# Two-layer trunk: retention and mLSTM, dense FFN, HGRN, mixture of experts

A Trainium2 kernel in raw Bass, and a series of changes to it. Each change is traced through the code, then its result is given.

The kernel programs five engines by hand inside one block, with named semaphores as the only order between them; SBUF regions of one `arena` are reused by later phases at printed column offsets. Dense phases pass results through eight PSUM banks with `filled` and `emptied` counts, weights stream through `RING` and `DRING` slots, and per-unit states go through the three slots of `ST`. The expert loop runs 8, 16 or 24 rounds: the tensor engine gathers tokens with `SE`, runs 11 chunks of gate/up, transpose and down matmuls, and scatters `Y` back with `STE`, while the scalar and vector engines work on each chunk in turn. Every wait in that loop is a per-round total times `it` plus a fixed offset: the position in the round and what was counted before the loop. By the PSUM page of the Trainium skill, matmuls complete in program order, the scalar and vector queues are strict FIFO, and an increment attached to an engine instruction fires on its completion.

## The inputs

The reference program's inputs, by name, type and shape:

~~~text
x_prompt: float32 [1, 256, 1024]
x_sample: float32 [8, 8, 1024]
state_ret: float32 [1, 8, 4, 128, 128]
state_mlstm_c: float32 [1, 8, 4, 128, 128]
state_mlstm_n: float32 [1, 8, 4, 128]
state_mlstm_m: float32 [1, 8, 4]
state_conv: float32 [1, 8, 3, 1024]
state_hgrn: float32 [1, 8, 8, 128, 128]
ln_mix: float32 [2, 1024]
ln_ffn: float32 [2, 1024]
ln_final: float32 [1024]
w_in_ab: float32 [1, 1024, 4104]
b_gates_ab: float32 [1, 8]
conv_w_ab: float32 [1, 4, 1024]
conv_b_ab: float32 [1, 1024]
ret_gn: float32 [1, 512]
ml_gn: float32 [1, 512]
w_out_ab: float32 [1, 1024, 1024]
w_in_c: float32 [1, 1024, 4096]
hg_lower: float32 [2, 1024]
hg_gn: float32 [1, 1024]
w_out_c: float32 [1, 1024, 1024]
w_ffn_gate: float32 [1, 1024, 2816]
w_ffn_up: float32 [1, 1024, 2816]
w_ffn_down: float32 [1, 2816, 1024]
w_router: float32 [1, 1024, 8]
b_router: float32 [1, 8]
w_moe_gate: float32 [1, 8, 1024, 2816]
w_moe_up: float32 [1, 8, 1024, 2816]
w_moe_down: float32 [1, 8, 2816, 1024]
~~~

## The kernel

This version passes the check below. Parts that the changes do not touch are left out, as marked.

~~~python
import math
from contextlib import ExitStack
import numpy as np
import concourse.bass as bass
from concourse import mybir
F32 = mybir.dt.float32
I32 = mybir.dt.int32
ALU = mybir.AluOpType
ACT = mybir.ActivationFunctionType
AX = mybir.AxisListType
P = 128
D = 1024
KD = D // P
TP = 256
NB, TS = 8, 8
SMP = NB * TS
NT = TP + SMP
BLK = [(0, 128), (128, 128), (256, 64)]
H4 = 4
HG = 8
DH = 128
FF = 2816
FT = FF // P
NE = 8
PAST = 2048
EPS = 1e-6
NCONV = 4
XW = 3 + TP + NB * (3 + TS)
CW = XW - 3
SX = 3 + TP
FC = 256
NFC = FF // FC
RING = 3
SLOT = 4096
NST = 3
DRING = 3
CAP = 128
BIG = 1024.0
GAMMA = [1.0 - 2.0 ** (-5.0 - h) for h in range(H4)]
CONST = {}
# ... lines 41 to 47 left out
NCONST = _at
PRM = {}
# ... lines 50 to 54 left out
NPRM = _at
def constants():
    c = np.zeros((P, NCONST), np.float32)
    def put(name, value):
        a, w = CONST[name]
        value = np.asarray(value, np.float64).reshape(len(value), w)
        c[:len(value), a:a + w] = value.astype(np.float32)
# ... lines 62 to 69 left out
    pos = np.concatenate([np.arange(TP), PAST + np.tile(np.arange(TS), NB)]).astype(np.float32)
# ... lines 71 to 97 left out
    put("reset", np.tile(np.where(start, 0.0, 1.0), (P, 1)))
    put("minrow", np.tile(np.where(start, -3e38, 3e38), (P, 1)))
# ... lines 100 to 109 left out
    put("slots", np.tile(np.arange(CAP), (P, 1)))
    put("tri", s < p[None, :])
    e = np.arange(NE)
    put("tie", np.tile((e[None, :] < e[:, None]).reshape(1, 64), (P, 1)))
    put("eps", np.full((P, 1), EPS))
    return c
def trunk_kernel(nc, A, O):
    with ExitStack() as ctx:
        def sb(name, shape, dt=F32):
            return ctx.enter_context(nc.sbuf_tensor(name, shape, dt))
        sems = {}
        def S(name):
            if name not in sems:
                sems[name] = ctx.enter_context(nc.semaphore(name))
            return sems[name]
        banks = [ctx.enter_context(nc.psum_tensor(f"bank{i}", [P, 512], F32)) for i in range(8)]
# ... lines 126 to 137 left out
        def C(name, rows=P):
            a, w = CONST[name]
            return cst[0:rows, a:a + w]
        def prow(name, k):
            return prm[:, PRM[name] + k:PRM[name] + k + 1]
        ident = C("ident")
        ones = C("ones")
        def region(at, *shape):
            n = math.prod(shape)
            v = arena[:, at:at + n]
            if len(shape) == 1:
                return v
            if len(shape) == 2:
                return v.rearrange("p (a b) -> p a b", b=shape[1])
            return v.rearrange("p (a b c) -> p a b c", b=shape[1], c=shape[2])
        Q = region(0, KD, NT)
        K = region(2560, KD, NT)
        G = region(5120, KD, NT)
        V = region(7680, 3, D)
        ST = region(10752, NST, NB, DH)
        KN = region(13824, 2, 3, DH)
        VX = region(14592, NB, DH)
        XC = region(15616, KD, XW)
        CV = region(18392, KD, CW)
        PB = region(21168, 2, 448)
        OR = region(22064, KD, NT)
        WB = region(24624, 448)
        EM = region(25072, 2, NT)
        ROW = region(25712, 3, NT)
        RS = region(15616, KD, NT)
        SQ = region(18392, 2, NT)
        ROT = region(22064, H4, NT)
        CUM = region(15616, KD, NT)
        LV = [region(18176, KD, NT), region(20736, KD, NT)]
        PH = region(23296, HG, 448)
        OH = region(20736, KD, NT)
        XN = region(0, 3, D)
        PN = region(3072, P)
        CN = region(3200, D)
        NN = region(4224, P)
        CT = region(24624, KD, 27)
        CO = arena[0:27, 19152:19152 + D]
        FT_A = region(0, FT, NT)
        SG = region(7040, 2, NT)
        SQF = region(7680, KD, NT)
        HN = region(0, 3, D)
        XG = region(3072, KD, CAP)
        Y = region(4096, D)
        AN = region(5120, 2, FC)
        AT = region(5632, 2, FC)
        SL = region(6144, 2, FC)
        STE = region(6656, NT)
        SE = region(6976, 3, CAP)
        SGE = region(7360, 3, CAP)
        WD = region(10752, DRING, 2048)
        YN = region(15616, 3, D)
        SRC = small[:, 0:24].rearrange("p (c r h) -> p c r h", c=3, r=2)
        NS0 = small[:, 24:56]
        NRAW = small[:, 56:92].rearrange("p (h n) -> p h n", n=9)
        NOUT = small[:, 92:128]
        LB = small[:, 128:136]
        OMLB = small[:, 136:144]
        LBT = small[:, 144:168].rearrange("p (a b) -> p a b", b=8)
        QE = small[:, 168:296].rearrange("p (a b) -> p a b", b=SMP)
        WPS = small[:, 296:424].rearrange("p (a b) -> p a b", b=SMP)
        rows = sb("rows", [H4, 6, NT])
        I_R, B_R, SRC_R, NGM_R, MT_R, WE_R = [rows[:, i, :] for i in range(6)]
        Z_R, L_R, T_R = [ROW[0:H4, i, :] for i in range(3)]
        wprow = sb("wprow", [H4, SMP])
        SPO = sb("SPO", [P, 2, DH])
        ES = C("decay")[:, 0:HG * SMP].rearrange("p (h n) -> p h n", n=SMP)
        NTO = region(24624 + 0, P)[0:36]
        LG = region(8192, 3, NE)
        CMP = region(8216, 3, 64)
        CM2 = region(8408, 3, 64)
        SELM = region(8600, 3, NE)
        GATE = region(8624, 3, NE)
        RANK = region(8648, 3, NE)
        V1 = sb("V1", [P, 3])
        RND = sb("RND", [P, 4])
        NIT = sb("NIT", [1, 1], I32)
        rsq = sb("rsq", [P, NT])
        MDEC = sb("MDEC", [P, 2, NB])
# ... lines 221 to 228 left out
        AB_ORDER = [4, 5, 6, 0, 1, 2, 3, 7]
        C_ORDER = [2, 3, 0, 1, 4, 5, 6, 7]
        plan = ([("ab", c) for c in AB_ORDER] + [("oab", c) for c in range(2)] + [("ffn", c) for c in range(NFC)]
                + [("fd", c) for c in range(KD)] + [("c", c) for c in C_ORDER] + [("oc", c) for c in range(2)])
        NDENSE = len(plan)
# ... lines 234 to 236 left out
        d_uses = [len(range(s, NFC, DRING)) for s in range(DRING)]
        last_dense = [max(range(s, NDENSE, RING)) for s in range(RING)]
        w_landed = [S(f"weights_landed_{s}") for s in range(RING)]
        d_landed = [S(f"down_landed_{s}") for s in range(DRING)]
        def chunk_view(key):
            n = place[key]
            slot = slots[n % RING]
            if key[0] == "fd":
                return slot[:, 0:FT * P].rearrange("p (k n) -> p k n", n=P)
            return slot.rearrange("p (k n) -> p k n", n=512)
        filled = {"act": S("filled_for_act"), "dve": S("filled_for_dve")}
        emptied = {"act": S("emptied_by_act"), "dve": S("emptied_by_dve")}
        count = {"act": 0, "dve": 0}
        ticket = {}
        chunk_read = {}
        def bank_of(kind, n):
            return banks[(0 if kind == "act" else 4) + n % 4]
        def after_fill(eng, name):
            kind, n = ticket[name]
            eng.wait_ge(filled[kind], n + 1)
        def after_empty(eng, name):
            kind, n = ticket[name]
            eng.wait_ge(emptied[kind], n + 1)
        def halves(X, j):
            m = 1 << j
            if j >= 3:
                w = X[:, :, 0:TP]
                if j == 7:
                    return w[:, :, 0:P], w[:, :, P:TP], w[:, :, P - 1:P]
                w = w.rearrange("p h (n m) -> p h n m", m=2 * m)
                return w[:, :, :, 0:m], w[:, :, :, m:2 * m], w[:, :, :, m - 1:m]
            w = X.rearrange("p h (n m) -> p (h n) m", m=2 * m)
            return w[:, :, 0:m], w[:, :, m:2 * m], w[:, :, m - 1:m]
        block = ctx.enter_context(nc.Block())
        @block.tensor
        def _(pe):
            mm = nc.tensor.matmul
            def open_bank(kind):
                n = count[kind]
                if n >= 4:
                    pe.wait_ge(emptied[kind], n - 3)
                return bank_of(kind, n)
            def close_bank(kind, ins, name):
                assert name not in ticket
                ticket[name] = (kind, count[kind])
                count[kind] += 1
                ins.then_inc(filled[kind], 1)
            def need_chunk(key):
                n = place[key]
                pe.wait_ge(w_landed[n % RING], 32 * (n // RING + 1))
                return chunk_view(key)
            def read_chunk(key, kind, name):
                chunk_read[place[key]] = (kind, ticket[name][1])
            def gemm_tile(w, cols, src, kind, name, ks, ready=None):
                b = open_bank(kind)
                for k in range(ks):
                    if ready is not None:
                        pe.wait_ge(S(ready), k + 1)
                    ins = mm(b[:, 0:NT], w[:, k, cols:cols + P], src[:, k, :], start=(k == 0), stop=(k == ks - 1))
                close_bank(kind, ins, name)
            def token_tiles(w, key, tag):
                for i, (t0, tn) in enumerate(BLK):
                    b = open_bank("dve")
                    for k in range(KD):
                        ins = mm(b[0:tn, :], hT[:, k, t0:t0 + tn], w[:, k, :], start=(k == 0), stop=(k == KD - 1))
                    close_bank("dve", ins, (tag, i))
                read_chunk(key, "dve", (tag, 2))
            def rms(tag):
                b = open_bank("act")
                for k in range(KD):
                    pe.wait_ge(S(tag + "_squares"), k + 1)
                    ins = mm(b[:, 0:NT], C("inv_d"), SQF[:, k, :], start=(k == 0), stop=(k == KD - 1))
                close_bank("act", ins, (tag, "ms"))
# ... lines 310 to 371 left out
            def scores(u):
                b = open_bank("dve")
                mm(b[:, 0:TP], K[:, u, 0:P], Q[:, u, 0:TP], start=True, stop=True)
                mm(b[:, TP:TP + P], K[:, u, P:TP], Q[:, u, P:TP], start=True, stop=True)
                ins = mm(b[0:SMP, 384:448], K[:, u, TP:NT], Q[:, u, TP:NT], start=True, stop=True)
                close_bank("dve", ins, ("sc", 0, u))
            def turn_keys(layer, u):
                b = open_bank("act")
                for i, (t0, tn) in enumerate(BLK):
                    ins = nc.tensor.transpose(b[0:tn, i * P:(i + 1) * P], K[:, u, t0:t0 + tn], ident)
                close_bank("act", ins, ("kn", layer, u))
            def weigh(b, left, probs, right, states):
                mm(b[:, 0:TP], left(0), probs[:, 0:TP], start=True, stop=False, skip_group_check=True)
                mm(b[:, P:TP], left(1), probs[:, TP:TP + P], start=False, stop=False, skip_group_check=True)
                ins = mm(b[:, TP:NT], left(2), probs[0:SMP, 384:448], start=False, stop=False, skip_group_check=True)
                if states is None:
                    return mm(b[:, TP:NT], ones, right, start=False, stop=True, skip_group_check=True)
                for s in range(NB):
                    ins = mm(b[:, TP + s * TS:TP + (s + 1) * TS], states[:, s, :], right[:, s * TS:(s + 1) * TS],
                             start=False, stop=(s == NB - 1), skip_group_check=True)
                return ins
            def outputs(layer, u, probs, probs_ready, right):
                values = lambda i: V[0:BLK[i][1], i, u * DH:(u + 1) * DH]
                probs_ready()
                pe.wait_ge(S(f"qe{layer}"), u + 1)
                pe.wait_ge(S(f"state_in_{layer}_{u % NST}"), 16 * (u // NST + 1))
                b = open_bank("dve")
                ins = weigh(b, values, probs, right, ST[:, u % NST])
                close_bank("dve", ins, ("num", layer, u))
                if layer == 0 and u >= H4:
                    b = open_bank("dve")
                    pe.wait_ge(S("qn"), u - H4 + 1)
                    ins = weigh(b, lambda i: ones[0:BLK[i][1], :], probs, WPS[:, u % 2, :], None)
                    close_bank("dve", ins, ("den", u))
            def state(layer, u):
# ... lines 407 to 450 left out
            def projection_out(kind):
                for c in range(2):
                    w = need_chunk((kind, c))
                    for m in range(4):
                        gemm_tile(w, m * P, hT, "dve", (kind, 4 * c + m), KD)
                    read_chunk((kind, c), "dve", (kind, 4 * c + 3))
# ... lines 457 to 492 left out
            for j in range(7, -1, -1):
                L = LV[j % 2]
                pe.wait_ge(S("level_k"), 8 - j)
                pe.wait_ge(S("level_q"), 8 - j)
                if j == 7:
# ... lines 498 to 554 left out
            def gather():
                for g in range(2):
                    for m in range(4):
                        for i, (t0, tn) in enumerate(BLK):
                            at = (4 * g + m) * P
                            ins = mm(banks[6 + g][:, m * CAP:(m + 1) * CAP], HN[0:tn, i, at:at + P], SE[0:tn, i, :],
                                     start=(i == 0), stop=(i == 2))
                    ins.then_inc(S("misc_full"), 1)
            pe.wait_ge(S("rounds_known"), 1)
            rounds = pe.value_load(NIT[0:1, 0:1], min_val=NE, max_val=3 * NE)
            pe.wait_ge(S("sel_ready"), 1)
            gather()
            with pe.Fori(0, rounds) as it:
                def gate_up(c):
                    s = c % RING
                    pe.wait_ge(w_landed[s], it * (32 * gu_uses[s]) + 32 * (dense_uses[s] + c // RING + 1))
                    if c >= 2:
                        pe.wait_ge(S("a_ready"), it * NFC + c - 1)
                    if c == 0:
                        pe.wait_ge(S("misc_done"), it * 10 + 2)
                    w = slots[s].rearrange("p (k n) -> p k n", n=512)
                    for k in range(KD):
                        ins = mm(banks[c % 2][:, :], XG[:, k, :], w[:, k, :], start=(k == 0), stop=(k == KD - 1))
                    ins.then_inc(S("gu_full"), 1)
                def turn(c):
                    pe.wait_ge(S("a_ready"), it * NFC + c + 1)
                    t = c if c < NFC - 1 else NFC
                    if c >= 2:
                        pe.wait_ge(S("t_copied"), it * 12 + t - 1)
                    for j in range(2):
                        ins = nc.tensor.transpose(banks[4 + t % 2][:, j * P:(j + 1) * P], AN[:, c % 2, j * P:(j + 1) * P],
                                                  ident)
                    ins.then_inc(S("t_full"), 1)
                def turn_selection():
                    t = NFC - 1
                    pe.wait_ge(S("t_copied"), it * 12 + t - 1)
                    for i, (t0, tn) in enumerate(BLK):
                        ins = nc.tensor.transpose(banks[4 + t % 2][:, t0:t0 + tn], SGE[0:tn, i, :], ident[0:tn, 0:tn])
                    ins.then_inc(S("t_full"), 1)
                def down(c):
                    s = c % DRING
                    pe.wait_ge(d_landed[s], it * (16 * d_uses[s]) + 16 * (c // DRING + 1))
                    t = c if c < NFC - 1 else NFC
                    pe.wait_ge(S("t_copied"), it * 12 + t + 1)
                    w = WD[:, s, :].rearrange("p (j n) -> p j n", n=D)
                    for j in range(2):
                        for g in range(2):
                            ins = mm(banks[2 + g][:, :], AT[:, c % 2, j * P:(j + 1) * P], w[:, j, g * 512:(g + 1) * 512],
                                     start=(c == 0 and j == 0), stop=(c == NFC - 1 and j == 1))
                    ins.then_inc(S("down_done"), 1)
                for c in range(NFC):
                    gate_up(c)
                    if c >= 1:
                        turn(c - 1)
                    if c >= 2:
                        down(c - 2)
                pe.wait_ge(S("sel_ready"), it + 2)
                pe.wait_ge(S("misc_done"), it * 10 + 2)
                gather()
                turn_selection()
                turn(NFC - 1)
                down(NFC - 2)
                down(NFC - 1)
                pe.wait_ge(S("y_copied"), it + 1)
                for m in range(KD):
                    pe.wait_ge(S("misc_done"), it * 10 + m + 3)
                    ins = mm(banks[6 + m % 2][:, 0:NT], Y[:, m * P:(m + 1) * P], STE, start=True, stop=True)
                    ins.then_inc(S("misc_full"), 1)
# ... lines 623 to 631 left out
        def _(sp):
# ... lines 633 to 659 left out
            def load_gate_up(e, c):
                v = slots[c % RING].rearrange("p (k n) -> p k n", n=512)
                sem = w_landed[c % RING]
                for part, w in enumerate((wg, wu)):
                    src = w[:, bass.ds(e, 1), :, c * FC:(c + 1) * FC].rearrange("p o k n -> p (o k) n")
                    sp.dma_start(v[:, :, part * FC:(part + 1) * FC], src).then_inc(sem, 16)
            def load_down(e, c):
                src = wd[:, bass.ds(e, 1), 2 * c:2 * c + 2, :].rearrange("p o k n -> p (o k) n")
                sp.dma_start(WD[:, c % DRING, :].rearrange("p (j n) -> p j n", n=D), src).then_inc(
                    d_landed[c % DRING], 16)
            def load_expert(e, done):
                for c in range(NFC + 2):
# ... lines 672 to 682 left out
                    if d >= 0:
                        if d == 0 and done is None:
                            for s in range(NST):
                                sp.wait_ge(S(f"state_out_{s}"), 16 * len(range(s, KD, NST)) * 2)
                        if d >= DRING:
                            sp.wait_ge(S("down_done"), d - DRING + 1 if done is None else done + (d - DRING + 1))
                        elif done is not None:
                            before = max(range(d, NFC, DRING))
                            sp.wait_ge(S("down_done"), done + (before + 1 - NFC))
                        load_down(e, d)
            load_expert(0, None)
# ... lines 694 to 707 left out
        def _(act):
            tick = {"n": 0}
            act_step = S("act_step")
            def step(ins):
                tick["n"] += 1
                ins.then_inc(act_step, 1)
                return tick["n"]
            def take(name):
                after_fill(act, name)
                kind, n = ticket[name]
                assert kind == "act"
                return bank_of("act", n)
            def free(ins):
                ins.then_inc(emptied["act"], 1)
# ... lines 722 to 738 left out
            def squares(tag, ready):
                for k in range(KD):
                    ready(k)
                    fn(SQF[:, k, :], xT[:, k, :], ACT.Square).then_inc(S(tag + "_squares"), 1)
            def root(tag):
                b = take((tag, "ms"))
                free(fn(RSQ, b[:, 0:NT], ACT.Sqrt, bias=C("eps")))
            RSQ = rsq[:, :]
# ... lines 747 to 797 left out
            after_empty(act, ("conv_out", 1))
            act.dma_start(O["conv_p"][0, 0], CO[0:3, :]).then_inc(S("stores"), 16)
            act.dma_start(O["conv_s"][0].rearrange("b j c -> (b j) c"), CO[3:27, :]).then_inc(S("stores"), 16)
            def keys(layer, u, scale):
                b = take(("kn", layer, u))
                for i, (t0, tn) in enumerate(BLK):
                    dst, src = KN[0:tn, u % 2, i, :], b[0:tn, i * P:(i + 1) * P]
                    ins = fn(dst, src, ACT.Copy) if scale is None else fn(dst, src, ACT.Copy, scale=scale(i, tn))
                free(ins)
# ... lines 807 to 838 left out
            after_empty(act, "n_out")
            act.dma_start(O["mn_s"][0].rearrange("b h k -> (b h) k"), NTO[0:32, :]).then_inc(S("stores"), 16)
            act.dma_start(O["mn_p"][0, 0], NTO[32:36, :]).then_inc(S("stores"), 16)
            act.dma_start(O["mm_s"][0].rearrange("b h -> h b"),
                          MT_R[:, TP:NT].rearrange("h (b t) -> h b t", t=TS)[:, :, TS - 1:TS].rearrange("h b o -> h (b o)"),
                          allow_slow_non_contiguous=True).then_inc(S("stores"), 16)
            act.dma_start(O["mm_p"][0].rearrange("b h -> h b"), MT_R[:, TP - 1:TP],
                          allow_slow_non_contiguous=True).then_inc(S("stores"), 16)
            def head_norm(dst, tag):
                for u in range(KD + 1):
                    if u < KD:
                        b = take((tag, "cen", u))
                        if u >= 2:
                            after_fill(act, (tag, "var", u - 2))
                        fn(dst[:, u, :], b[:, 0:NT], ACT.Copy)
                        free(fn(SQ[:, u % 2, :], b[:, 0:NT], ACT.Square))
                    if u > 0:
                        free(fn(RS[:, u - 1, :], take((tag, "var", u - 1))[:, 0:NT], ACT.Sqrt, bias=C("eps")))
# ... lines 857 to 879 left out
            for h in range(HG):
                act.wait_ge(S("forget"), h + 1)
                fn(LV[1][:, h, :], LV[1][:, h, :], ACT.Ln).then_inc(S("forget_ln"), 1)
            for j in range(7, -1, -1):
                act.wait_ge(S("level_diff"), 8 - j)
                L = LV[j % 2]
                cols = slice(0, TP) if j >= 3 else slice(0, NT)
                fn(L[:, :, cols], L[:, :, cols], ACT.Exp).then_inc(S("level_exp"), 1)
            act.wait_ge(S("end_diff"), 1)
            fn(LV[0][:, :, :], LV[0][:, :, :], ACT.Exp).then_inc(S("end_exp"), 1)
            fn(ES[:, :, :], CUM[:, :, TP:NT], ACT.Exp).then_inc(S("end_exp"), 1)
            for u in range(HG + 1):
# ... lines 892 to 899 left out
                for g in range(2):
                    free(fn(HN[0:tn, i, g * 512:(g + 1) * 512], take(("hn", i, g))[0:tn, :], ACT.Copy))
            act.wait_ge(S("router_diff"), 1)
            fn(GATE[:, :, :], GATE[:, :, :], ACT.Exp).then_inc(S("router_exp"), 1)
            act.wait_ge(S("rounds_known"), 1)
            rounds = act.value_load(NIT[0:1, 0:1], min_val=NE, max_val=3 * NE)
            with act.Fori(0, rounds) as it:
                def silu(c):
                    act.wait_ge(S("gu_full"), it * NFC + c + 1)
                    if c >= 2:
                        act.wait_ge(S("a_ready"), it * NFC + c - 1)
                    fn(SL[:, c % 2, :], banks[c % 2][:, 0:FC], ACT.Silu).then_inc(S("silu_done"), 1)
                def turned(c):
                    t = c if c < NFC - 1 else NFC
                    act.wait_ge(S("t_full"), it * 12 + t + 1)
                    if c >= 2:
                        act.wait_ge(S("down_done"), it * NFC + c - 1)
                    fn(AT[:, c % 2, :], banks[4 + t % 2][:, 0:FC], ACT.Copy).then_inc(S("t_copied"), 1)
                silu(0)
                for c in range(1, NFC):
                    silu(c)
                    turned(c - 1)
                act.wait_ge(S("t_full"), it * 12 + NFC)
                act.wait_ge(S("misc_full"), it * 10 + 2)
                fn(STE, banks[4][:, 0:NT], ACT.Copy).then_inc(S("t_copied"), 1)
                turned(NFC - 1)
                act.wait_ge(S("down_done"), it * NFC + NFC)
                fn(Y[:, 0:512], banks[2][:, :], ACT.Copy)
                fn(Y[:, 512:1024], banks[3][:, :], ACT.Copy).then_inc(S("y_copied"), 1)
            act.wait_ge(S("misc_done"), rounds * 10 + 2)
            squares("n4", lambda k: None)
            root("n4")
            for i, (t0, tn) in enumerate(BLK):
                for g in range(2):
                    free(fn(YN[0:tn, i, g * 512:(g + 1) * 512], take(("yn", i, g))[0:tn, :], ACT.Copy))
            act.wait_ge(S("stores"), 16 * 6)
            for r in range(2):
                act.wait_ge(S(f"sp_stored_{r}"), 16 * 8)
        @block.vector
        def _(dve):
# ... lines 940 to 942 left out
            def step(ins):
                tick["n"] += 1
                ins.then_inc(dve_step, 1)
                dve.wait_ge(dve_step, tick["n"])
            def take(name):
                after_fill(dve, name)
                kind, n = ticket[name]
                assert kind == "dve"
                return bank_of("dve", n)
            def free(ins):
                ins.then_inc(emptied["dve"], 1)
            def normed(tag, gain, row):
                after_empty(dve, (tag, "ms"))
                step(v.reciprocal(rsq[:, :], rsq[:, :]))
                for k in range(KD):
                    v.scalar_tensor_tensor(out=hT[:, k, :], in0=xT[:, k, :], scalar=prow(gain, row + k), in1=rsq[:, :],
                                           op0=ALU.mult, op1=ALU.mult).then_inc(S(tag + "_h"), 1)
            def add_to_x(name, k):
                b = take(name)
                free(v.tensor_tensor(xT[:, k, :], xT[:, k, :], b[:, 0:NT], ALU.add))
# ... lines 963 to 966 left out
            def values(layer, c, cols):
                for i, (t0, tn) in enumerate(BLK):
                    free(v.tensor_copy(V[0:tn, i, cols:cols + 512], take((("V", layer, c), i))[0:tn, :]))
            after_empty(dve, ("gate", 1))
            v.scalar_tensor_tensor(out=T_R, in0=Z_R, scalar=-1.0, in1=Z_R, op0=ALU.mult,
                                   op1=ALU.max).then_inc(S("gate_abs"), 1)
            dve.wait_ge(S("gate_ln"), 1)
            step(v.scalar_tensor_tensor(out=Z_R, in0=Z_R, scalar=0.0, in1=L_R, op0=ALU.min, op1=ALU.subtract))
# ... lines 975 to 986 left out
            v.tensor_tensor(seq(WE_R), seq(SRC_R), seq(NGM_R)[:, :, TS - 1:TS].to_broadcast([H4, NB, TS]),
                            ALU.add).then_inc(S("gate_exps_in"), 1)
            after_empty(dve, ("ab", 5, 3))
            after_empty(dve, "carry")
# ... lines 991 to 1001 left out
            for r, X in enumerate((Q, K)):
# ... lines 1003 to 1008 left out
                step(v.tensor_tensor(X4, X4, wide(cos, P), ALU.mult))
                v.tensor_tensor(X4, X4, ROT, ALU.add).then_inc(S("rope_done"), 1)
                dve.wait_ge(S("rope_done"), r + 1)
            values(0, 0, 0)
            def new_states(layer, u, scale):
                slot = ST[:, u % NST]
                for g in range(2):
                    b = take(("ss", layer, u, g))
                    for s in range(4):
                        q = 4 * g + s
                        ins = v.scalar_tensor_tensor(out=slot[:, q, :], in0=slot[:, q, :], scalar=scale(q),
                                                     in1=b[:, s * DH:(s + 1) * DH], op0=ALU.mult, op1=ALU.add)
                    free(ins)
# ... lines 1022 to 1091 left out
            def mix(src, tag, gains, gate):
                for u in range(KD):
                    after_empty(dve, (tag, "var", u))
                    step(v.reciprocal(RS[:, u, :], RS[:, u, :]))
                    ins = v.scalar_tensor_tensor(out=hT[:, u, :], in0=src[:, u, :], scalar=gains(u), in1=RS[:, u, :],
                                                 op0=ALU.mult, op1=ALU.mult)
                    if gate(u):
                        step(ins)
                        ins = v.tensor_tensor(hT[:, u, :], hT[:, u, :], G[:, u, :], ALU.mult)
                    ins.then_inc(S("mix0" if tag == "hn0" else "mix1"), 1)
# ... lines 1102 to 1111 left out
            low = prm[:, PRM["hg_lower"]:PRM["hg_lower"] + 16].rearrange("p (a b) -> p a b", b=8)
            step(v.tensor_tensor(LBT[:, 2, :], low[:, 0, :], low[:, 1, :], ALU.max))
            v.tensor_tensor(LBT[:, 0, :], low[:, 0, :], LBT[:, 2, :], ALU.subtract)
            v.tensor_tensor(LBT[:, 1, :], low[:, 1, :], LBT[:, 2, :], ALU.subtract).then_inc(S("lb_max"), 1)
            dve.wait_ge(S("lb_exp"), 1)
            step(v.tensor_tensor(LBT[:, 2, :], LBT[:, 0, :], LBT[:, 1, :], ALU.add))
            step(v.reciprocal(LBT[:, 2, :], LBT[:, 2, :]))
            step(v.tensor_tensor(LB, LBT[:, 1, :], LBT[:, 2, :], ALU.mult))
            step(v.tensor_scalar(OMLB, LB, -1.0, 1.0, ALU.mult, ALU.add))
            normed("n2", "ln_mix", 8)
            for h in range(HG):
                after_empty(dve, ("c", 2 + h // 4, h % 4))
                v.tensor_scalar(LV[1][:, h, :], K[:, h, :], OMLB[:, h:h + 1], LB[:, h:h + 1], ALU.mult,
                                ALU.add).then_inc(S("forget"), 1)
                dve.wait_ge(S("forget"), h + 1)
                ins = v.tensor_scalar(K[:, h, :], LV[1][:, h, :], -1.0, 1.0, ALU.mult, ALU.add)
                ins.then_inc(S("hgrn_k"), 1)
            values(1, 0, 0)
            values(1, 1, 512)
            for h in range(HG):
                dve.wait_ge(S("forget_ln"), h + 1)
                ins = v.tensor_tensor_scan(CUM[:, h, :], C("reset"), LV[1][:, h, :], 0.0, ALU.mult, ALU.add)
            step(ins)
            after_empty(dve, ("c", 1, 3))
            def level_differences(j):
                L = LV[j % 2]
                ls, lt, _ = halves(L, j)
                cs, ct, ref = halves(CUM, j)
                v.tensor_tensor(lt, ct, ref.to_broadcast(list(ct.shape)), ALU.subtract)
                v.tensor_tensor(ls, ref.to_broadcast(list(cs.shape)), cs, ALU.subtract).then_inc(S("level_diff"), 1)
            def level_queries(j):
                L = LV[j % 2]
                _, lt, _ = halves(L, j)
                _, qt, _ = halves(Q, j)
                dve.wait_ge(S("level_exp"), 8 - j)
                v.tensor_tensor(lt, lt, qt, ALU.mult).then_inc(S("level_q"), 1)
            level = C("level").rearrange("p (j n) -> p j n", n=P)
            diag = lambda h: PH[:, h, 0:512 - 64].rearrange("p n -> p n")
            def level_scores(j):
                if j == 7:
                    for g in range(2):
                        b = take(("lv", j, g))
                        free(v.tensor_copy(PH[:, 4 * g:4 * g + 4, P:TP], b[:, :].rearrange("p (h n) -> p h n", n=P)))
                    return
                for h in range(0, HG, 2):
                    b = take(("lv", j, h))
# ... lines 1158 to 1160 left out
                            ins = v.copy_predicated(PH[:, h + q, at:at + P], level[:, j, :].bitcast(mybir.dt.uint32),
                                                    b[:, (2 * q + i) * P:(2 * q + i + 1) * P])
                    free(ins)
                if j < 3:
                    b = take(("lv", j, "s"))
                    mask = level[0:SMP, j, 0:SMP].bitcast(mybir.dt.uint32)
                    for h in range(HG):
                        ins = v.copy_predicated(PH[0:SMP, h, 384:448], mask, b[0:SMP, h * SMP:(h + 1) * SMP])
                    free(ins)
            dve.wait_ge(S("stores"), 16 * 6)
            level_differences(7)
            for h in range(0, HG, 2):
                b = take(("diag", h))
                bv = b[:, :].rearrange("p (h i n) -> p h i n", i=2, n=P)
                for q in range(2):
                    v.tensor_tensor(PH[:, h + q, 0:P], bv[:, q, 0, :], ident, ALU.mult)
                    ins = v.tensor_tensor(PH[:, h + q, TP:384], bv[:, q, 1, :], ident, ALU.mult)
                free(ins)
            b = take(("diag", "s"))
# ... lines 1180 to 1182 left out
            for j in range(7, -1, -1):
# ... lines 1184 to 1186 left out
                level_scores(j)
            end = LV[0]
            v.tensor_tensor(end[:, :, 0:TP], CUM[:, :, TP - 1:TP].to_broadcast([P, HG, TP]), CUM[:, :, 0:TP], ALU.subtract)
            for h in range(HG):
# ... lines 1191 to 1244 left out
            step(v.tensor_scalar(RND[:, 2:3], RND[:, 0:1], 2 * CAP + 0.5, 8.0, ALU.is_gt, ALU.mult))
            step(v.tensor_tensor(RND[:, 3:4], RND[:, 1:2], RND[:, 2:3], ALU.add))
            v.tensor_scalar(NIT[0:1, 0:1], RND[0:1, 3:4], float(NE), None, ALU.add).then_inc(S("rounds_known"), 1)
            def select(dst, e, gated):
                for i, (t0, tn) in enumerate(BLK):
                    rank = RANK[0:tn, i, bass.ds(e, 1)]
                    if gated:
                        ins = v.tensor_scalar(dst[0:tn, i, :], C("slots", tn), rank, GATE[0:tn, i, bass.ds(e, 1)],
                                              ALU.is_equal, ALU.mult)
                    else:
                        ins = v.tensor_scalar(dst[0:tn, i, :], C("slots", tn), rank, None, ALU.is_equal)
                return ins
            def gathered():
                for g in range(2):
                    v.tensor_copy(XG[:, 4 * g:4 * g + 4, :].rearrange("p k n -> p (k n)"),
                                  banks[6 + g][:, :]).then_inc(S("misc_done"), 1)
            select(SE, 0, False).then_inc(S("sel_ready"), 1)
            dve.wait_ge(S("misc_full"), 2)
            gathered()
            dve.wait_ge(S("rounds_known"), 1)
            rounds = dve.value_load(NIT[0:1, 0:1], min_val=NE, max_val=3 * NE)
            with dve.Fori(0, rounds) as it:
                e = it & (NE - 1)
                e1 = (it + 1) & (NE - 1)
                dve.wait_ge(S("misc_done"), it * 10 + 2)
                select(SGE, e, True).then_inc(S("sge_ready"), 1)
                select(SE, e1, False).then_inc(S("sel_ready"), 1)
                for c in range(NFC):
                    dve.wait_ge(S("silu_done"), it * NFC + c + 1)
                    if c >= 2:
                        dve.wait_ge(S("t_full"), it * 12 + c - 1)
                    v.tensor_tensor(AN[:, c % 2, :], SL[:, c % 2, :], banks[c % 2][:, FC:2 * FC],
                                    ALU.mult).then_inc(S("a_ready"), 1)
                dve.wait_ge(S("sge_ready"), it + 1)
                for i in range(3):
                    r = RANK[:, i, bass.ds(e, 1)]
                    v.tensor_scalar(r, r, -float(CAP), None, ALU.add)
                dve.wait_ge(S("misc_full"), it * 10 + 4)
                gathered()
                for m in range(KD):
                    dve.wait_ge(S("misc_full"), it * 10 + m + 5)
                    v.tensor_tensor(xT[:, m, :], xT[:, m, :], banks[6 + m % 2][:, 0:NT],
                                    ALU.add).then_inc(S("misc_done"), 1)
            dve.wait_ge(S("misc_done"), rounds * 10 + 2)
            normed("n4", "ln_final", 0)
        @block.gpsimd
        def _(pool):
            g = nc.gpsimd
            g.memset(XC[:, :, 0:3], 0.0).then_inc(S("history_zero"), 1)
            def src_of(layer, u):
                if layer:
                    return A["state_hgrn"][0, :, u]
                return A["state_ret"][0, :, u] if u < H4 else A["state_mlstm_c"][0, :, u - H4]
            def dst_of(layer, u):
                if layer:
                    return O["hg_s"][0, :, u]
                return O["ret_s"][0, :, u] if u < H4 else O["mc_s"][0, :, u - H4]
            def load_state(layer, u):
                pool.dma_start(ST[:, u % NST], src_of(layer, u).rearrange("b k v -> k b v")).then_inc(
                    S(f"state_in_{layer}_{u % NST}"), 16)
            def store_state(layer, u):
                after_empty(pool, ("ss", layer, u, 1))
                pool.dma_start(dst_of(layer, u).rearrange("b k v -> k b v"), ST[:, u % NST]).then_inc(
                    S(f"state_out_{u % NST}"), 16)
            def spread(layer, u):
                if u >= 1:
                    after_fill(pool, ("ss", layer, u - 1, 1))
                v1 = V[0:SMP, 2, u * DH:(u + 1) * DH].unsqueeze(1).to_broadcast([SMP, NB, DH])
                m = C("bmask", SMP).unsqueeze(2).to_broadcast([SMP, NB, DH])
                g.tensor_tensor(VX[0:SMP], v1, m, ALU.mult).then_inc(S(f"vx{layer}"), 1)
            for u in range(NST):
                load_state(0, u)
            pool.wait_ge(S("conv_sum"), 1)
            pool.wait_ge(S("history_zero"), 1)
            g.tensor_copy(CT[:, :, 0:3], XC[:, :, TP:SX])
            for k in range(KD):
                tail = XC[:, k, SX:XW].rearrange("p (b t) -> p b t", t=3 + TS)[:, :, TS:TS + 3]
                ins = g.tensor_copy(CT[:, k, 3:27].rearrange("p (b t) -> p b t", t=3), tail)
            ins.then_inc(S("conv_tail"), 1)
            pool.wait_ge(S("conv_silu"), KD)
            g.tensor_scalar(K[:, H4:KD, :], K[:, H4:KD, :], DH ** -0.5, None, ALU.mult).then_inc(S("keys_scaled"), 1)
            after_empty(pool, (("V", 0, 0), 2))
            stored = [0] * NST
            for layer in range(2):
                if layer:
                    after_empty(pool, (("V", 1, 1), 2))
                    for u in range(NST):
                        pool.wait_ge(S(f"state_out_{u}"), 16 * stored[u])
                        load_state(1, u)
                    for j in range(7, -1, -1):
                        pool.wait_ge(S("level_exp"), 8 - j)
                        ls, ks = halves(LV[j % 2], j)[0], halves(K, j)[0]
                        g.tensor_tensor(ls, ls, ks, ALU.mult).then_inc(S("level_k"), 1)
                for u in range(KD + 1):
                    if u < KD:
                        spread(layer, u)
                    if u > 0:
                        store_state(layer, u - 1)
                        stored[(u - 1) % NST] += 1
                        if u - 1 + NST < KD:
                            pool.wait_ge(S(f"state_out_{(u - 1) % NST}"), 16 * stored[(u - 1) % NST])
                            load_state(layer, u - 1 + NST)
            for s in range(NST):
                pool.wait_ge(S(f"state_out_{s}"), 16 * stored[s])
_IN = ["x_prompt", "x_sample", "state_ret", "state_mlstm_c", "state_mlstm_n", "state_mlstm_m", "state_conv",
       "state_hgrn", "ln_mix", "ln_ffn", "ln_final", "w_in_ab", "b_gates_ab", "conv_w_ab", "conv_b_ab", "ret_gn",
       "ml_gn", "w_out_ab", "w_in_c", "hg_lower", "hg_gn", "w_out_c", "w_ffn_gate", "w_ffn_up", "w_ffn_down",
       "w_router", "b_router", "w_moe_gate", "w_moe_up", "w_moe_down"]
_OUT = [("y_prompt", (1, TP, D)), ("y_sample", (NB, TS, D)),
# ... lines 1354 to 1359 left out
def kernel(**inputs):
    import concourse.bacc as bacc
    from concourse.bass_utils import run_bass_kernel_spmd
    nc = bacc.Bacc("TRN2", target_bir_lowering=False, num_devices=1)
    arrays = {f"in_{name}": np.ascontiguousarray(inputs[name]) for name in _IN}
    arrays["in_cst"] = constants()
    ins = {name[3:]: nc.dram_tensor(name, a.shape, F32, kind="ExternalInput").ap() for name, a in arrays.items()}
    outs = {name: nc.dram_tensor(f"out_{name}", shape, F32, kind="ExternalOutput").ap() for name, shape in _OUT}
    trunk_kernel(nc, ins, outs)
    r = run_bass_kernel_spmd(nc, [arrays], core_ids=[0])
    return tuple(r.results[0][f"out_{name}"] for name, _ in _OUT)
~~~

## The check

Each version is built for the chip and then run in the instruction-level simulator with its race detector on. The run must end, and the outputs must be finite and agree with the reference within bounds. A version can fail by a data race (a PSUM bank conflict among them), a semaphore race, a deadlock, NaN or inf, wrong values, a read of memory that it has not written, or a refusal by the build. The simulator fills memory that was never written with NaN and refuses most reads of bytes that still belong to an earlier tile.

## Change 1, to the kernel above

~~~diff
--- before.py
+++ after.py
@@ -568,8 +568,7 @@
                 def gate_up(c):
                     s = c % RING
                     pe.wait_ge(w_landed[s], it * (32 * gu_uses[s]) + 32 * (dense_uses[s] + c // RING + 1))
-                    if c >= 2:
-                        pe.wait_ge(S("a_ready"), it * NFC + c - 1)
+                    pe.wait_ge(S("a_ready"), it * NFC + max(c - 1, 0))
                     if c == 0:
                         pe.wait_ge(S("misc_done"), it * 10 + 2)
                     w = slots[s].rearrange("p (k n) -> p k n", n=512)
@@ -579,7 +578,9 @@
                 def turn(c):
                     pe.wait_ge(S("a_ready"), it * NFC + c + 1)
                     t = c if c < NFC - 1 else NFC
-                    if c >= 2:
+                    if c == 0:
+                        pe.wait_ge(S("t_copied"), it * 12)
+                    else:
                         pe.wait_ge(S("t_copied"), it * 12 + t - 1)
                     for j in range(2):
                         ins = nc.tensor.transpose(banks[4 + t % 2][:, j * P:(j + 1) * P], AN[:, c % 2, j * P:(j + 1) * P],
@@ -596,6 +597,8 @@
                     pe.wait_ge(d_landed[s], it * (16 * d_uses[s]) + 16 * (c // DRING + 1))
                     t = c if c < NFC - 1 else NFC
                     pe.wait_ge(S("t_copied"), it * 12 + t + 1)
+                    if c == 0:
+                        pe.wait_ge(S("y_copied"), it)
                     w = WD[:, s, :].rearrange("p (j n) -> p j n", n=D)
                     for j in range(2):
                         for g in range(2):
@@ -906,14 +909,12 @@
             with act.Fori(0, rounds) as it:
                 def silu(c):
                     act.wait_ge(S("gu_full"), it * NFC + c + 1)
-                    if c >= 2:
-                        act.wait_ge(S("a_ready"), it * NFC + c - 1)
+                    act.wait_ge(S("a_ready"), it * NFC + max(c - 1, 0))
                     fn(SL[:, c % 2, :], banks[c % 2][:, 0:FC], ACT.Silu).then_inc(S("silu_done"), 1)
                 def turned(c):
                     t = c if c < NFC - 1 else NFC
                     act.wait_ge(S("t_full"), it * 12 + t + 1)
-                    if c >= 2:
-                        act.wait_ge(S("down_done"), it * NFC + c - 1)
+                    act.wait_ge(S("down_done"), it * NFC + max(c - 1, 0))
                     fn(AT[:, c % 2, :], banks[4 + t % 2][:, 0:FC], ACT.Copy).then_inc(S("t_copied"), 1)
                 silu(0)
                 for c in range(1, NFC):
@@ -1271,14 +1272,14 @@
                 select(SE, e1, False).then_inc(S("sel_ready"), 1)
                 for c in range(NFC):
                     dve.wait_ge(S("silu_done"), it * NFC + c + 1)
-                    if c >= 2:
-                        dve.wait_ge(S("t_full"), it * 12 + c - 1)
+                    dve.wait_ge(S("t_full"), it * 12 + max(c - 1, 0))
                     v.tensor_tensor(AN[:, c % 2, :], SL[:, c % 2, :], banks[c % 2][:, FC:2 * FC],
                                     ALU.mult).then_inc(S("a_ready"), 1)
                 dve.wait_ge(S("sge_ready"), it + 1)
                 for i in range(3):
                     r = RANK[:, i, bass.ds(e, 1)]
-                    v.tensor_scalar(r, r, -float(CAP), None, ALU.add)
+                    ins = v.tensor_scalar(r, r, -float(CAP), None, ALU.add)
+                ins.then_inc(S("rank_moved"), 1)
                 dve.wait_ge(S("misc_full"), it * 10 + 4)
                 gathered()
                 for m in range(KD):
~~~

The change extends the expert loop's waits on `a_ready`, `t_copied`, `down_done` and `t_full` to the first chunks of a round, adds a `y_copied` wait before `down(0)`, and makes the last `RANK` update increment `rank_moved`. Two things are to be checked: whether every threshold at `c` below 2 is reached by earlier rounds alone, and whether `t - 1` in `turn` counts the copy that frees its bank.

`NFC` is 11, so a round raises `a_ready` and `down_done` 11 times each, `t_full` and `t_copied` 12 times each, and `y_copied` once. At `c` of 0 or 1, `max(c - 1, 0)` is 0, and the thresholds are `it * 11`, `it * 12` or `it`, the totals of `it` finished rounds. In the round before, `turn(10)` already waited for the eleventh `a_ready`, `down(10)` for the twelfth `t_copied`, the scalar engine for the eleventh `down_done`, and the `Y` matmuls for `y_copied`. The twelfth `t_full` is `turn(10)` itself. No threshold needs a step of the waiting round.

Transpose `t` writes `banks[4 + t % 2]`, last used by `t - 2`. The scalar copies run in the same order: `turned(0)` to `turned(9)`, `STE` as number 10, `turned(10)` as number 11. The copy of `t - 2` is therefore the round's count `t - 1`. `turn(10)` has `t` 11 and waits for 10 copies, which includes number 9 from `banks[5]`. `turn(0)` and `turn(1)` both wait for `it * 12`, which covers the previous round's copies 10 and 11.

Verdict: it passes the check.

Result: the version passed the check.

## Change 2, on top of change 1

~~~diff
--- before.py
+++ after.py
@@ -1267,19 +1267,18 @@
             with dve.Fori(0, rounds) as it:
                 e = it & (NE - 1)
                 e1 = (it + 1) & (NE - 1)
-                dve.wait_ge(S("misc_done"), it * 10 + 2)
+                dve.wait_ge(S("t_full"), it * 12)
                 select(SGE, e, True).then_inc(S("sge_ready"), 1)
                 select(SE, e1, False).then_inc(S("sel_ready"), 1)
+                for i in range(3):
+                    r = RANK[:, i, bass.ds(e, 1)]
+                    ins = v.tensor_scalar(r, r, -float(CAP), None, ALU.add)
+                ins.then_inc(S("rank_moved"), 1)
                 for c in range(NFC):
                     dve.wait_ge(S("silu_done"), it * NFC + c + 1)
                     dve.wait_ge(S("t_full"), it * 12 + max(c - 1, 0))
                     v.tensor_tensor(AN[:, c % 2, :], SL[:, c % 2, :], banks[c % 2][:, FC:2 * FC],
                                     ALU.mult).then_inc(S("a_ready"), 1)
-                dve.wait_ge(S("sge_ready"), it + 1)
-                for i in range(3):
-                    r = RANK[:, i, bass.ds(e, 1)]
-                    ins = v.tensor_scalar(r, r, -float(CAP), None, ALU.add)
-                ins.then_inc(S("rank_moved"), 1)
                 dve.wait_ge(S("misc_full"), it * 10 + 4)
                 gathered()
                 for m in range(KD):
~~~

The change opens the vector round with a wait on `t_full` instead of `misc_done`, and moves the `RANK` update ahead of the chunk loop without its `sge_ready` wait. Two things are to be checked: whether `t_full` at `it * 12` covers the last reads of `SE` and `SGE`, and whether each `RANK` update follows the `select` that reads the column and is complete before a later `select` reads it.

`SE` is read by `gather()` and `SGE` by `turn_selection()`, and both stand before `turn(NFC - 1)` in the tensor round. That turn's last transpose is the round's twelfth `t_full`, and matmuls complete in program order, so `it * 12` covers both reads. In round 0 the threshold is 0, but `dve.wait_ge(S("misc_full"), 2)` before the loop already follows the first gather.

`select(SGE, e, True)` reads `RANK[0:tn, i, bass.ds(e, 1)]` as a per-partition scalar for `i` of 0, 1 and 2, and its last instruction, on the 64-row block, raises `sge_ready`. Three instructions of `select(SE, e1, False)` follow, and then the update rewrites column `e` of the same three blocks. The wait for `sge_ready` at `it + 1` is gone from between them. In round 0 the vector engine's last knowledge of itself comes through `misc_full`, which reaches back only to `select(SE, 0, False)`. The VectorE page of the Trainium skill says the gap between vector instructions is not a data-visibility fence. The `RANK` write is unordered against the read.

Verdict: it fails with a data race.

Result: the version failed with a data race.

~~~text
RaceCondition: Single-core race (core 0)
WRITE(arena) without proper synchronization with prior op READ(arena) which is DVE instruction #697, but this WRITE is only synchronized with DVE instructions through #692.
Prior Instruction I-5290 : DVE TensorScalarPtr out=[dt.float32@arena_set+7616:[[26880, 64], [1, 128]]] in=[dt.float32@cst_set+5076:[[5397, 64], [1, 128]], dt.float32@arena_set:R[DVE_tmp_5295][[26880, 64], [1, 1]], dt.float32@arena_set:R[DVE_tmp_5301][[26880, 64], [1, 1]]] op0=AluOpType.is_equal reverse0=False op1=AluOpType.mult reverse1=False apply_transpose=False is_tensor_scalar_addr=False is_scalar_tensor_tensor=False is_tensor_tensor_scan=False negate_second_output=False  update:S[sge_ready]++1
[cut]
~~~

## Change 3, on top of change 1

~~~diff
--- before.py
+++ after.py
@@ -578,9 +578,7 @@
                 def turn(c):
                     pe.wait_ge(S("a_ready"), it * NFC + c + 1)
                     t = c if c < NFC - 1 else NFC
-                    if c == 0:
-                        pe.wait_ge(S("t_copied"), it * 12)
-                    else:
+                    if c >= 2:
                         pe.wait_ge(S("t_copied"), it * 12 + t - 1)
                     for j in range(2):
                         ins = nc.tensor.transpose(banks[4 + t % 2][:, j * P:(j + 1) * P], AN[:, c % 2, j * P:(j + 1) * P],
@@ -1267,7 +1265,8 @@
             with dve.Fori(0, rounds) as it:
                 e = it & (NE - 1)
                 e1 = (it + 1) & (NE - 1)
-                dve.wait_ge(S("misc_done"), it * 10 + 2)
+                dve.wait_ge(S("rank_moved"), it)
+                dve.wait_ge(S("t_full"), it * 12)
                 select(SGE, e, True).then_inc(S("sge_ready"), 1)
                 select(SE, e1, False).then_inc(S("sel_ready"), 1)
                 for c in range(NFC):
~~~

The change limits the `t_copied` wait in `turn` to chunks from 2 on and replaces the vector round's opening `misc_done` wait by waits on `rank_moved` and `t_full`. Two things are to be checked: whether the scalar engine has read `banks[4]` and `banks[5]` before the next round's `turn(0)` and `turn(1)` write them, and whether the new waits order every reuse of `SE`, `SGE` and `RANK`.

`turn(0)` writes `banks[4]` and `turn(1)` writes `banks[5]`. Their last users in the round before are transposes 10 and 11, which the scalar engine copies into `STE` and `AT` as the round's `t_copied` counts 11 and 12. In that same round `down(10)` has `t` 11 and waits for `t_copied` at its round's base plus 12, which is `it * 12` as seen from the next round. The tensor engine has passed that wait before it reaches `turn(0)`. In round 0 the dropped thresholds were 0, so nothing is lost there.

`SE` is last read by `gather()` and `SGE` by `turn_selection()`; both precede `turn(10)`, the twelfth `t_full`, so `it * 12` covers them. Before round 0 the wait for `misc_full` at 2 covers the first gather. Each round's third `RANK` update raises `rank_moved` once, behind the other two on a strict FIFO queue, so `it` means that every earlier round's update is finished before a `select` reads. Within the round, `sge_ready` at `it + 1` still stands between the read of column `e` and its update.

Verdict: it passes the check.

Result: the version passed the check.

## Change 4, on top of change 1

~~~diff
--- before.py
+++ after.py
@@ -1134,6 +1134,16 @@
                 ins = v.tensor_tensor_scan(CUM[:, h, :], C("reset"), LV[1][:, h, :], 0.0, ALU.mult, ALU.add)
             step(ins)
             after_empty(dve, ("c", 1, 3))
+            def halves(X, j):
+                m = 1 << j
+                if j >= 3:
+                    w = X[:, :, 0:TP]
+                    if j == 7:
+                        return w[:, :, 0:P], w[:, :, P:TP], w[:, :, P - 1:P]
+                    w = w.rearrange("p h (n m) -> p h n m", m=2 * m)
+                    return w[:, :, :, 0:m], w[:, :, :, m:2 * m], w[:, :, :, m - 1:m]
+                w = X.rearrange("p h (n m) -> p (h n) m", m=2 * m)
+                return w[:, :, 0:m], w[:, :, m:2 * m], w[:, :, m - 1:m]
             def level_differences(j):
                 L = LV[j % 2]
                 ls, lt, _ = halves(L, j)
@@ -1267,7 +1277,8 @@
             with dve.Fori(0, rounds) as it:
                 e = it & (NE - 1)
                 e1 = (it + 1) & (NE - 1)
-                dve.wait_ge(S("misc_done"), it * 10 + 2)
+                dve.wait_ge(S("rank_moved"), it)
+                dve.wait_ge(S("t_full"), it * 12)
                 select(SGE, e, True).then_inc(S("sge_ready"), 1)
                 select(SE, e1, False).then_inc(S("sel_ready"), 1)
                 for c in range(NFC):
~~~

The change defines a copy of `halves` inside the vector block and replaces the opening `misc_done` wait of the vector round by waits on `rank_moved` and `t_full`. Two things are to be checked: whether every use of `halves` in that block comes after the new definition and gets the same views, and whether the two waits order the reuse of `SE`, `SGE` and `RANK` across rounds.

The printed calls of `halves` in the vector block are in `level_differences` and `level_queries`, both defined directly below the new copy. The copy's body is the shared one line for line and uses the same `TP` and `P`. At `j` 7 it returns columns 0 to 128, 128 to 256 and column 127; for `j` of 3 to 6 it splits the 256 prompt columns; below 3 it splits all 320. The Pool loop keeps the shared definition and multiplies the same first halves of `LV[j % 2]`, so the engines agree on the views.

`SE` is last read by `gather()` and `SGE` by `turn_selection()`. Both come before `turn(10)`, whose last transpose is the round's twelfth `t_full`, so `it * 12` follows both reads. For round 0, the wait for `misc_full` at 2 ahead of the loop follows the first gather. `rank_moved` rises once a round, on the last of three `RANK` updates, so `it` proves that all earlier updates are complete before `select` reads a column. The update of column `e` still waits for `sge_ready` at `it + 1`.

Verdict: it passes the check.

Result: the version passed the check.

## Change 5, to the kernel above

~~~diff
--- before.py
+++ after.py
@@ -912,8 +912,7 @@
                 def turned(c):
                     t = c if c < NFC - 1 else NFC
                     act.wait_ge(S("t_full"), it * 12 + t + 1)
-                    if c >= 2:
-                        act.wait_ge(S("down_done"), it * NFC + c - 1)
+                    act.wait_ge(S("down_done"), it * NFC + max(c - 1, 0))
                     fn(AT[:, c % 2, :], banks[4 + t % 2][:, 0:FC], ACT.Copy).then_inc(S("t_copied"), 1)
                 silu(0)
                 for c in range(1, NFC):
~~~

The change makes `turned` wait on `down_done` for every chunk, with the count of the finished rounds as the threshold for the first two. Two things are to be checked: whether `down_done` reaches `it * NFC` without a step that itself needs the waiting copy, and whether the threshold at each `c` covers the last `down` that read `AT[:, c % 2, :]`.

`down_done` rises once per chunk, 11 times a round, on the last matmul of each `down`. At `c` of 0 or 1 the new threshold is `it * 11`, the total of `it` finished rounds. In the round before, the scalar engine itself executed `act.wait_ge(S("down_done"), it * NFC + NFC)` with that round's `it`, which is this same number, ahead of its copies into `Y`. The wait is met when `turned(0)` reaches it, so no step of the current round is needed. In round 0 the threshold is 0.

`turned(c)` writes `AT[:, c % 2, :]`, and the reader before it is `down(c - 2)`, the round's count `c - 1`. For `c` of 2 to 10 the threshold is `it * 11 + c - 1`, as it was. For `c` 0 the reader is `down(10)` of the round before, and for `c` 1 it is `down(9)`; both lie within `it * 11`. The tensor program issues `down(c - 2)` after `turn(c - 1)` and before `turn(c)`, so that count never depends on the copy that waits for it.

Verdict: it passes the check.

Result: the version passed the check.

## Change 6, to the kernel above

~~~diff
--- before.py
+++ after.py
@@ -596,6 +596,8 @@
                     pe.wait_ge(d_landed[s], it * (16 * d_uses[s]) + 16 * (c // DRING + 1))
                     t = c if c < NFC - 1 else NFC
                     pe.wait_ge(S("t_copied"), it * 12 + t + 1)
+                    if c == 0:
+                        pe.wait_ge(S("y_copied"), it)
                     w = WD[:, s, :].rearrange("p (j n) -> p j n", n=D)
                     for j in range(2):
                         for g in range(2):
@@ -906,8 +908,7 @@
             with act.Fori(0, rounds) as it:
                 def silu(c):
                     act.wait_ge(S("gu_full"), it * NFC + c + 1)
-                    if c >= 2:
-                        act.wait_ge(S("a_ready"), it * NFC + c - 1)
+                    act.wait_ge(S("a_ready"), it * NFC + max(c - 1, 0))
                     fn(SL[:, c % 2, :], banks[c % 2][:, 0:FC], ACT.Silu).then_inc(S("silu_done"), 1)
                 def turned(c):
                     t = c if c < NFC - 1 else NFC
~~~

The change adds a `y_copied` wait before `down(0)` and makes `silu` wait on `a_ready` for every chunk, the first two included. Two things are to be checked: whether `y_copied` at `it` means that `banks[2]` and `banks[3]` have been read into `Y` before `down(0)` overwrites them, and whether `a_ready` reaches `it * NFC` without needing the `silu` that waits for it.

The scalar engine ends each round by copying `banks[2]` into `Y[:, 0:512]` and `banks[3]` into `Y[:, 512:1024]`. `y_copied` rises once, on the second copy, behind the first on a strict FIFO queue. A count of `it` therefore means that both banks were read in all `it` earlier rounds, before `down(0)` restarts them with `start=True`. The tensor engine had already waited for this number before the `Y` matmuls of the round before, so the new wait blocks nothing, and in round 0 it asks for 0.

`a_ready` rises 11 times a round, once per vector product, and each product needs the `silu_done` of its own chunk. At `c` of 0 or 1 the threshold is `it * 11`, made up only of products of finished rounds, whose `silu` calls precede this one in the scalar program. It also covers the buffer: `SL[:, 0, :]` was last read by product 10 and `SL[:, 1, :]` by product 9 of the round before. From `c` 2 on, `it * 11 + c - 1` counts product `c - 2`, as it did.

Verdict: it passes the check.

Result: the version passed the check.

## Change 7, on top of change 6

~~~diff
--- before.py
+++ after.py
@@ -596,8 +596,6 @@
                     pe.wait_ge(d_landed[s], it * (16 * d_uses[s]) + 16 * (c // DRING + 1))
                     t = c if c < NFC - 1 else NFC
                     pe.wait_ge(S("t_copied"), it * 12 + t + 1)
-                    if c == 0:
-                        pe.wait_ge(S("y_copied"), it)
                     w = WD[:, s, :].rearrange("p (j n) -> p j n", n=D)
                     for j in range(2):
                         for g in range(2):
~~~

The change removes the wait on `y_copied` that stood before the matmuls of `down(0)` in each round. Two things are to be checked: whether another wait of the tensor engine ensures that `banks[2]` and `banks[3]` have been copied into `Y` before `down(0)` restarts them, and whether the remaining `t_copied` wait ensures that `AT[:, 0, :]` holds the current round's chunk.

`down(0)` restarts `banks[2]` and `banks[3]` with `start=True`. Their readers are the two scalar copies into `Y` at the end of a round, and `y_copied` rises on the second, behind the first on a strict FIFO queue. In every round the tensor engine executes `pe.wait_ge(S("y_copied"), it + 1)` before its eight matmuls on `Y`. Seen from the next round, that count is `it`, the number the removed line asked for, and the wait stands earlier in the same program. In round 0 the removed threshold was 0 and ordered nothing.

`down(0)` keeps `pe.wait_ge(S("t_copied"), it * 12 + t + 1)` with `t` 0. Each round makes 12 copies in one order, with `turned(0)` first, so the count `it * 12 + 1` is this round's copy into `AT[:, 0, :]`. The previous round's twelve copies reach only `it * 12` and cannot satisfy it. The next write of that half is `turned(2)`, which waits for `down_done` at `it * 11 + 1`, the end of `down(0)`. The slot therefore holds the current chunk for the whole read.

Verdict: it passes the check.

Result: the version passed the check.

## Change 8, to the kernel above

~~~diff
--- before.py
+++ after.py
@@ -568,8 +568,7 @@
                 def gate_up(c):
                     s = c % RING
                     pe.wait_ge(w_landed[s], it * (32 * gu_uses[s]) + 32 * (dense_uses[s] + c // RING + 1))
-                    if c >= 2:
-                        pe.wait_ge(S("a_ready"), it * NFC + c - 1)
+                    pe.wait_ge(S("a_ready"), it * NFC + max(c - 1, 0))
                     if c == 0:
                         pe.wait_ge(S("misc_done"), it * 10 + 2)
                     w = slots[s].rearrange("p (k n) -> p k n", n=512)
~~~

The change makes `gate_up` wait on `a_ready` for every chunk, using the count of the finished rounds as the threshold for the first two. Two things are to be checked: whether `a_ready` reaches `it * NFC` without a vector step that depends on the waiting `gate_up`, and whether the threshold at each `c` covers the last reads of `banks[c % 2]` by the scalar and vector engines.

`a_ready` rises 11 times a round, once per vector product. At `c` of 0 or 1 the new threshold is `it * 11`, the products of `it` finished rounds. In the round before, `turn(10)` executed `pe.wait_ge(S("a_ready"), it * NFC + c + 1)` with that round's `it`, which is the same total, earlier in the same tensor program. The wait is met when `gate_up(0)` and `gate_up(1)` reach it, and no product of the current round is asked for. In round 0 the threshold is 0.

`gate_up(c)` writes `banks[c % 2]`. The scalar `silu` reads columns 0 to 256 and the vector product reads columns 256 to 512. A product starts only after the `silu_done` of its own chunk, so one `a_ready` count proves both reads. The previous user of the bank is chunk `c - 2`, whose product is the round's count `c - 1`, the threshold for `c` of 2 to 10. For `c` 0 the previous user is chunk 10 of the round before, and for `c` 1 it is chunk 9, and `it * 11` includes both.

Verdict: it passes the check.

Result: the version passed the check.
